# A change to a kernel

A Trainium2 kernel in Tile. Each change is traced through the code before it is run; then its result is given, and at the end why.

## The inputs

From the reference program:

~~~python
D_MODEL = 1024
BATCH = 1
SEQ = 256
DEPTH = 1
PLE_DIM = 256
LRU_WIDTH = D_MODEL
LRU_BLOCKS = 8
LRU_BLOCK = LRU_WIDTH // LRU_BLOCKS
CONV_WIDTH = 4
LRU_C = 8.0
LRU_A_MIN = 0.9
LRU_A_MAX = 0.999
GLA_HEADS = 4
GLA_DK = D_MODEL // 2 // GLA_HEADS
GLA_DV = D_MODEL // GLA_HEADS
GLA_RANK = 16
GLA_TAU = 16.0
GLA_CHUNK = 64
N_EXPERTS = 32
TOP_K = 4
D_FF = D_MODEL
SWIGLU_LIMIT = 7.0
SWIGLU_ALPHA = 1.702
MOE_BLOCK = 128
LN_EPS = 1e-5
RMS_EPS = 1e-5
DEEPNORM_ALPHA = (2.0 * DEPTH) ** 0.25
DEEPNORM_BETA = (8.0 * DEPTH) ** -0.25
IN_WIDTHS = [LRU_WIDTH, LRU_WIDTH, GLA_HEADS * GLA_DK, GLA_HEADS * GLA_DK,
             GLA_HEADS * GLA_DV, GLA_HEADS * GLA_DV, GLA_RANK, D_MODEL, D_MODEL]
IN_TOTAL = int(sum(IN_WIDTHS))
IN_SPLITS = [int(s) for s in np.cumsum(IN_WIDTHS)[:-1]]
kernel_name = "hybrid_rglru_gla_moe_deepnorm_ple"
_first_inputs = setup_inputs
~~~

The reference program's inputs, by name, type and shape:

~~~text
x: float32 [1, 256, 1024]
p: float32 [1, 1, 256, 256]
w_in: float32 [1, 1024, 7184]
conv_w: float32 [1, 4, 1024]
conv_b: float32 [1, 1024]
lru_w_r: float32 [1, 8, 128, 128]
lru_b_r: float32 [1, 1024]
lru_w_i: float32 [1, 8, 128, 128]
lru_b_i: float32 [1, 1024]
lru_lambda: float32 [1, 1024]
gla_w_gate: float32 [1, 16, 512]
gla_b_gate: float32 [1, 512]
gla_norm_g: float32 [1, 256]
w_out: float32 [1, 1024, 1024]
ln1_g: float32 [1, 1024]
ln1_b: float32 [1, 1024]
w_router: float32 [1, 1024, 32]
b_router: float32 [1, 32]
w_up: float32 [1, 32, 1024, 2048]
b_up: float32 [1, 32, 2048]
w_down: float32 [1, 32, 1024, 1024]
b_down: float32 [1, 32, 1024]
ln2_g: float32 [1, 1024]
ln2_b: float32 [1, 1024]
w_ple: float32 [1, 256, 1024]
w_ple_gate: float32 [1, 1024, 1024]
b_ple_gate: float32 [1, 1024]
~~~

## The kernel

This version passes the check below.

~~~python
from contextlib import ExitStack
import concourse.bass as bass
import concourse.tile as tile
from concourse import mybir
from concourse._compat import with_exitstack
from concourse.masks import make_identity
F32 = mybir.dt.float32
F32R = mybir.dt.float32r
BF = mybir.dt.bfloat16
I32 = mybir.dt.int32
U32 = mybir.dt.uint32
AF = mybir.ActivationFunctionType
OP = mybir.AluOpType
PSUM = bass.MemoryType.PSUM
T, D, KD = 256, 1024, 8
H, NE, C = 4, 32, 64
ALPHA = 2.0 ** 0.25
EPS = 1e-5
LIM = 7.0
OFF = 16384.0
COLS = {"xa": 0, "ga": 1024, "q": 2048, "k": 2560, "v": 3072, "go": 4096, "ma": 5136, "mb": 6160}
class Slots:
    def __init__(self, pool, n):
        self.pool, self.free, self.keep, self.held = pool, list(range(n)), 0, {}
    def take(self, name, shape=(2048,), dtype=F32, kept=True):
        if kept:
            self.keep -= 1
        assert self.free, (name, self.keep, list(self.held))
        i = self.free.pop(0)
        self.held[name] = i
        t = self.pool.tile([128, 2048], dtype, name=name, tag=f"slot{i}", bufs=1)
        if len(shape) == 1:
            return t
        letters = "abcd"[:len(shape)]
        return t.rearrange(f"p ({' '.join(letters)}) -> p {' '.join(letters)}", **dict(zip(letters, shape)))
class Stream:
    def __init__(self, nc, slots):
        self.nc, self.slots, self.items, self.next, self.tiles = nc, slots, [], 0, {}
    def add(self, key, src, shape):
        self.items.append((key, src, shape))
    def pump(self, upto=1 << 30):
        while self.next < min(upto, len(self.items)) and len(self.slots.free) > self.slots.keep:
            key, src, shape = self.items[self.next]
            t = self.slots.take("_".join(map(str, key)), shape, kept=False)
            h = shape[0] // 2 if self.next == 0 else shape[0]
            for i in range(0, shape[0], h):
                self.nc.sync.dma_start(t[:, i:i + h], src[:, i:i + h])
            self.tiles[key] = t
            self.next += 1
    def get(self, key):
        return self.tiles[key]
    def done(self, key):
        del self.tiles[key]
        self.give("_".join(map(str, key)))
    def give(self, *names, keep=0):
        self.slots.keep += keep
        for name in names:
            self.slots.free.append(self.slots.held.pop(name))
        self.pump()
@with_exitstack
def hybrid_layer(ctx, tc, x, p, w_in, conv_w, conv_b, lru_w_r, lru_b_r, lru_w_i, lru_b_i, lru_lambda,
                 gla_w_gate, gla_b_gate, gla_norm_g, w_out, ln1_g, ln1_b, w_router, b_router,
                 w_up, b_up, w_down, b_down, ln2_g, ln2_b, w_ple, w_ple_gate, b_ple_gate, out, dbg=None):
    nc = tc.nc
    V, A, G, PE, SP = nc.vector, nc.scalar, nc.gpsimd, nc.tensor, nc.sync
    NS, PLE = 22, 28
    cp = ctx.enter_context(tc.tile_pool(name="cp", bufs=1))
    slots = Slots(ctx.enter_context(tc.tile_pool(name="slots", bufs=1)), NS)
    ps = ctx.enter_context(tc.tile_pool(name="ps", bufs=1, space=PSUM))
    ctx.enter_context(tc.manual_schedule())
    def dump(name, ap):
        if dbg is not None and name in dbg:
            SP.dma_start(dbg[name], ap)
    def pt(tag, shape, name):
        return ps.tile(shape, F32, name=name, tag=tag, bufs={"a": 4, "b": 2, "c": 2}[tag])
    st = Stream(nc, slots)
    take, give = slots.take, st.give
    PIECES = [(n, i) for n, m in (("xa", 4), ("q", 2), ("k", 2), ("v", 4), ("ga", 4), ("ma", 4), ("go", 4)) for i in range(m)]
    PIECES += [("mb", 0), ("mb", 1), ("wo", 0), ("mb", 2), ("wo", 1), ("mb", 3), ("wo", 2), ("wo", 3)]
    w_in_v = w_in[0].rearrange("(k p) c -> p k c", p=128)
    w_out_v = w_out[0].rearrange("(k p) c -> p k c", p=128)
    for n, i in PIECES:
        if n == "wo":
            st.add((n, i), w_out_v[:, 2 * i:2 * i + 2, :], (2, 1024))
        else:
            c0 = COLS[n] + 256 * i
            st.add((n, i), w_in_v[:, :, c0:c0 + 256], (8, 256))
    order = []
    for e in range(NE + 1):
        ups = [] if e == NE else [(("up", e, k), w_up[0, e].rearrange("(k p) c -> p k c", p=128)[:, k:k + 1, :], (1, 2048)) for k in range(KD)]
        dns = [] if e == 0 else [(("dn", e - 1, q), w_down[0, e - 1].rearrange("(q p j) c -> p q j c", p=128, j=2)[:, q, :, :], (2, 1024)) for q in range(4)]
        order += ups[:3] + dns + ups[3:]
        if e == PLE - 1:
            order.append((("ple", 0), w_ple[0].rearrange("(k p) c -> p k c", p=128), (2, 1024)))
    wpg = w_ple_gate[0].rearrange("(k p) c -> p k c", p=128)
    for i in range(4):
        order.append((("pg", i), wpg[:, 2 * i:2 * i + 2, :], (2, 1024)))
    for item in order:
        st.add(*item)
    X = cp.tile([128, 2, D], F32, name="X")
    ident = cp.tile([128, 128], F32, name="ident")
    parT = cp.tile([128, 128], F32, name="parT")
    parTB = cp.tile([128, 128], F32, name="parTB")
    wrt = cp.tile([128, KD, NE], F32, name="wrt")
    bub = cp.tile([128, 2048], BF, name="bub")
    bd = cp.tile([128, D], F32, name="bd")
    iota64 = cp.tile([128, 2, C], F32, name="iota64")
    iota32 = cp.tile([128, NE], F32, name="iota32")
    tri = cp.tile([128, 128], F32, name="tri")
    ones = cp.tile([128, 128], F32, name="ones")
    epsc = cp.tile([128, 1], F32, name="epsc")
    fold = cp.tile([128, NE], F32, name="fold")
    foldb = cp.tile([128, NE], BF, name="foldb")
    csb = cp.tile([128, 2, NE], F32, name="csb")
    xh = take("xh", (KD, T), F32R, kept=False)
    xl = take("xl", (KD, T), F32R, kept=False)
    gw = take("gw", (2, 8, 128), kept=False)
    wr, wi = gw[:, 0], gw[:, 1]
    slots.keep = 6 + 8
    c1 = ctx.enter_context(ExitStack())
    p1 = c1.enter_context(tc.tile_pool(name="p1", bufs=1, side="right"))
    c3 = c1.enter_context(ExitStack())
    p3 = c3.enter_context(tc.tile_pool(name="p3", bufs=1, side="right"))
    par = p3.tile([128, 128], F32, name="par")
    parB = p3.tile([128, 128], F32, name="parB")
    wglr = p3.tile([128, KD, 16], F32, name="wglr")
    wglh = p3.tile([128, KD, 16], F32R, name="wglh")
    wgll = p3.tile([128, KD, 16], F32R, name="wgll")
    wgt = bd[0:16, 0:512]
    mk = p3.tile([128, 6, C], I32, name="mk")
    eye64 = p3.tile([128, C], F32, name="eye64")
    ii = p3.tile([128, C], I32, name="ii")
    jj = p3.tile([128, C], I32, name="jj")
    gt = p3.tile([128, C], I32, name="gt")
    for t in range(2):
        SP.dma_start(X[:, t, :], x[0, t * 128:(t + 1) * 128, :])
    V.memset(par, 0.0)
    V.memset(parB, 0.0)
    V.memset(ones, 1.0)
    V.memset(epsc, EPS)
    make_identity(nc, ident)
    G.iota(ii, pattern=[[1, C]], base=0, channel_multiplier=0)
    G.iota(jj, pattern=[[0, C]], base=0, channel_multiplier=1)
    ROWS = {}
    r0 = 0
    early = ("cw", "cb", "br", "bi", "lam", "bg")
    for name, src, n in (("cw", conv_w[0].rearrange("k (b c) -> (k b) c", c=128), 32),
                         ("cb", conv_b.rearrange("o (b c) -> (o b) c", c=128), 8),
                         ("br", lru_b_r.rearrange("o (b c) -> (o b) c", c=128), 8),
                         ("bi", lru_b_i.rearrange("o (b c) -> (o b) c", c=128), 8),
                         ("lam", lru_lambda.rearrange("o (b c) -> (o b) c", c=128), 8),
                         ("bg", gla_b_gate.rearrange("o (b c) -> (o b) c", c=128), 4),
                         ("ng", gla_norm_g.rearrange("o (b c) -> (o b) c", c=128), 2),
                         ("g1", ln1_g.rearrange("o (b c) -> (o b) c", c=128), 8),
                         ("b1", ln1_b.rearrange("o (b c) -> (o b) c", c=128), 8),
                         ("g2", ln2_g.rearrange("o (b c) -> (o b) c", c=128), 8),
                         ("b2", ln2_b.rearrange("o (b c) -> (o b) c", c=128), 8)):
        ROWS[name] = r0
        r0 += n
        if name in early:
            A.dma_start(par[r0 - n:r0, :], src)
        else:
            if name == "ng":
                r0 = ROWS[name] = 0
                r0 = n
            G.dma_start(parB[r0 - n:r0, :], src)
    st.pump(2)
    SP.dma_start(wr, lru_w_r[0].rearrange("b c d -> c b d"))
    SP.dma_start(wi, lru_w_i[0].rearrange("b c d -> c b d"))
    st.pump(3)
    SP.dma_start(wglr, w_in_v[:, :, 5120:5136])
    SP.dma_start(wgt, gla_w_gate[0])
    st.pump()
    G.memset(tri, 1.0)
    G.affine_select(out=tri, in_=tri, compare_op=OP.is_gt, fill=0.0, base=0, pattern=[[1, 128]], channel_multiplier=-1)
    G.iota(iota64, pattern=[[0, 2], [1, C]], base=-int(OFF), channel_multiplier=0, allow_small_or_imprecise_dtypes=True)
    G.iota(iota32, pattern=[[1, NE]], base=0, channel_multiplier=0, allow_small_or_imprecise_dtypes=True)
    V.tensor_scalar(jj, jj, 63, None, op0=OP.bitwise_and)
    V.tensor_tensor(gt, ii, jj, op=OP.is_gt)
    V.tensor_tensor(eye64, ii, jj, op=OP.is_equal)
    V.tensor_tensor(ii, ii, jj, op=OP.bitwise_xor)
    for lv in range(6):
        V.tensor_scalar(jj, ii, lv, None, op0=OP.logical_shift_right)
        V.scalar_tensor_tensor(mk[:, lv, :], jj, 1, gt, op0=OP.is_equal, op1=OP.mult)
    V.tensor_tensor(fold, ident[:, 0:32], ident[:, 32:64], op=OP.add)
    V.tensor_tensor(fold, fold, ident[:, 64:96], op=OP.add)
    V.tensor_tensor(fold, fold, ident[:, 96:128], op=OP.add)
    V.tensor_copy(foldb, fold)
    yb = vv = FF = None
    def take_yb():
        nonlocal yb
        yb = take("yb", (8, T))
    def take_vv():
        nonlocal vv
        vv = take("vv", (2, D))
    def take_FF():
        nonlocal FF
        FF = take("FF", (H, 4, 128))
        G.memset(FF, 0.0)
    def hold(n):
        slots.keep += n
    def pc(name, i):
        return (parT if name in early else parTB)[:, ROWS[name] + i:ROWS[name] + i + 1]
    W3 = {}
    def split(n):
        if n >= len(PIECES):
            return
        key = PIECES[n]
        w = st.get(key)
        f = w.rearrange("p a b -> p (a b)")
        hi, lo = take(f"whi{n}", dtype=F32R), take(f"wlo{n}", dtype=F32R)
        W3[key] = [t.rearrange("p (a b) -> p a b", a=w.shape[1]) for t in (hi, lo)]
        for s in (slice(0, 1024), slice(1024, 2048)):
            A.activation(hi[:, s], f[:, s], AF.Copy)
            V.tensor_tensor(lo[:, s], f[:, s], hi.bitcast(F32)[:, s], op=OP.subtract)
        st.done(key)
    def split_done(key):
        n = PIECES.index(key)
        give(f"whi{n}", f"wlo{n}", keep=2 if n + 3 < len(PIECES) else 0)
    def w3(key, fn):
        return fn(W3[key][0]), fn(W3[key][1])
    def mm3(o, l, r, ks, first=True, last=True):
        n = [(k, i, j) for i, j in ((0, 0), (0, 1), (1, 0)) for k in ks]
        for m, (k, i, j) in enumerate(n):
            PE.matmul(o, lhsT=l(k)[i], rhs=r(k)[j], start=first and m == 0, stop=last and m == len(n) - 1)
    def xs(k):
        return xh[:, k, :], xl[:, k, :]
    for k2 in range(4):
        px = pt("a", [128, 2, T], "px")
        for t in range(2):
            for k in range(2):
                kk = 2 * k2 + k
                PE.transpose(px[:, k, t * 128:(t + 1) * 128], X[:, t, kk * 128:(kk + 1) * 128], ident)
        sl = slice(2 * k2, 2 * k2 + 2)
        A.activation(xh[:, sl, :], px, AF.Copy)
        V.tensor_tensor(xl[:, sl, :], px, xh.bitcast(F32)[:, sl, :], op=OP.subtract)
    split(0)
    pp = pt("b", [128, 128], "pp")
    PE.transpose(pp, par, ident)
    V.tensor_copy(parT, pp)
    split(1)
    rr, ix, aa, ya = (take(n, (8, T)) for n in ("rr", "ix", "aa", "ya"))
    gk = take("gk", (2, 4, T))
    gc = take("gc", (2, 4, T))
    gq = take("gq", (2, 4, T))
    gd = take("gd", (2, 4, T))
    qT, kT, bc = gk[:, 0], gk[:, 1], gc[:, 0]
    S = gc[:, 1, 0:2].rearrange("p a (b i) -> p (a b) i", i=C)
    zb, ez = gq[:, 0], gd[:, 0]
    lamc = p3.tile([128, 8], F32, name="lamc")
    nlam = p3.tile([128, 8], F32, name="nlam")
    lu = p3.tile([128, 8], F32, name="lu")
    lw = p3.tile([128, 8], F32, name="lw")
    lw2 = p3.tile([128, 8], F32, name="lw2")
    gT = bd[0:16, 512:768]
    lam = parT[:, ROWS["lam"]:ROWS["lam"] + 8]
    def lru_decay():
        V.scalar_tensor_tensor(lu, lam, -1.0, lam, op0=OP.mult, op1=OP.min)
        A.activation(lu, lu, AF.Exp)
        G.tensor_scalar(lw, lu, 2.0, None, op0=OP.add)
    def lru_decay2():
        V.reciprocal(lw, lw)
        G.tensor_tensor(lw, lw, lu, op=OP.mult)
        G.tensor_tensor(lw2, lw, lw, op=OP.mult)
        G.tensor_scalar(lamc, lw2, 1.0 / 19.0, None, op0=OP.mult)
        for m in (17, 15, 13, 11, 9, 7, 5, 3):
            G.tensor_scalar(lamc, lamc, 1.0 / m, None, op0=OP.add)
            G.tensor_tensor(lamc, lamc, lw2, op=OP.mult)
        G.tensor_scalar(lamc, lamc, 1.0, None, op0=OP.add)
        G.tensor_tensor(lamc, lamc, lw, op=OP.mult)
        G.tensor_scalar(nlam, lam, -8.0, 0.0, op0=OP.mult, op1=OP.max)
        G.tensor_scalar(lamc, lamc, 16.0, None, op0=OP.mult)
        G.tensor_tensor(lamc, lamc, nlam, op=OP.add)
        G.tensor_scalar(nlam, lamc, -1.0, None, op0=OP.mult)
    def glr_split():
        A.activation(wglh, wglr, AF.Copy)
        V.tensor_tensor(wgll, wglr, wglh.bitcast(F32), op=OP.subtract)
    def par_late():
        pp = pt("b", [128, 128], "pp")
        PE.transpose(pp, parB, ident)
        V.tensor_copy(parTB, pp)
    def glr():
        pg = pt("b", [128, T], "pg")
        mm3(pg[:16, :], lambda k: (wglh[:, k, :], wgll[:, k, :]), xs, range(KD))
        V.tensor_copy(gT, pg[:16, :])
    def decay1():
        for h2 in range(2):
            pz = pt("b", [128, 2, T], "pz")
            for h in (2 * h2, 2 * h2 + 1):
                PE.matmul(pz[:, h % 2, :], lhsT=wgt[:, h * 128:(h + 1) * 128], rhs=gT, start=True, stop=True)
            for h in (2 * h2, 2 * h2 + 1):
                V.tensor_scalar(zb[:, h, :], pz[:, h % 2, :], pc("bg", h), None, op0=OP.add)
        V.scalar_tensor_tensor(ez, zb, -1.0, zb, op0=OP.mult, op1=OP.min)
    def decay2():
        A.activation(ez, ez, AF.Exp)
    def decay3():
        A.activation(ez, ez, AF.Ln, bias=1.0)
    def decay4():
        V.scalar_tensor_tensor(zb, zb, 0.0, ez, op0=OP.min, op1=OP.subtract)
        for h in range(H):
            V.tensor_tensor_scan(bc[:, h, :], ones[:, 0:1].to_broadcast([128, T]), zb[:, h, :], 0.0, op0=OP.mult, op1=OP.add)
    def clear_bd():
        G.memset(bd, 0.0)
    def late_loads():
        A.dma_start(wrt, w_router[0].rearrange("(k p) e -> p k e", p=128))
        lru["brt"] = p1.tile([1, NE], F32, name="brt")
        A.dma_start(lru["brt"], b_router)
        A.dma_start(bd[:32], b_down[0])
        A.dma_start(bd[32:33], ln1_b)
        A.dma_start(bd[64:65], ln1_g)
        A.dma_start(bd[65:66], ln2_g)
        A.dma_start(bd[66:67], ln2_b)
        A.dma_start(bd[67:68], b_ple_gate)
    xc, QK, lru = {}, {}, {}
    def proj(n, b):
        o = pt("b" if n == "mb" else "a", [128, T], "pj")
        key, c = (n, b // 2), b % 2
        i = PIECES.index(key)
        if c == 0:
            split(i + 2)
        mm3(o, lambda k: w3(key, lambda w: w[:, k, c * 128:(c + 1) * 128]), xs, range(KD))
        if c:
            split_done(key)
        return o
    def conv(b, o):
        t = xc[b] = aa[:, b]
        V.tensor_scalar(t, o, pc("cw", 24 + b), pc("cb", b), op0=OP.mult, op1=OP.add)
        for s in (1, 2, 3):
            V.scalar_tensor_tensor(t[:, s:], o[:, :T - s], pc("cw", (3 - s) * 8 + b), t[:, s:], op0=OP.mult, op1=OP.add)
    def lru_gates(b):
        t = xc.pop(b)
        o = pt("b", [128, 2, T], "lg")
        PE.matmul(o[:, 0, :], lhsT=wr[:, b, :], rhs=t, start=True, stop=True)
        PE.matmul(o[:, 1, :], lhsT=wi[:, b, :], rhs=t, start=True, stop=True)
        A.activation(rr[:, b, :], o[:, 0, :], AF.Sigmoid, bias=pc("br", b))
        A.activation(ix[:, b, :], o[:, 1, :], AF.Sigmoid, bias=pc("bi", b))
        G.tensor_tensor(ix[:, b, :], ix[:, b, :], t, op=OP.mult)
    def lru_exp(bs):
        for b in bs:
            A.activation(aa[:, b, :], rr[:, b, :], AF.Exp, scale=nlam[:, b:b + 1])
    def lru_tanh(bs):
        for b in bs:
            A.activation(rr[:, b, :], rr[:, b, :], AF.Tanh, scale=lamc[:, b:b + 1])
    def lru_sq(h):
        A.activation(ya[:, h], aa[:, h], AF.Square)
    def lru_one(h):
        V.scalar_tensor_tensor(rr[:, h], ya[:, h], 1.0, rr[:, h], op0=OP.add, op1=OP.mult)
    def lru_sqrt(h):
        A.activation(rr[:, h], rr[:, h], AF.Sqrt)
    def lru_in(h):
        V.tensor_tensor(rr[:, h], rr[:, h], ix[:, h], op=OP.mult)
    def lru_scan(bs):
        for b in bs:
            V.tensor_tensor_scan(ya[:, b, :], aa[:, b, :], rr[:, b, :], 0.0, op0=OP.mult, op1=OP.add)
    def half(t, r, s):
        if len(t.shape) == 3:
            t = t.rearrange("p h t -> p (h t)")
        return t.rearrange("p (m r s) -> p m r s", r=2, s=s)[:, :, r, :]
    def lvl_prep(lv):
        s = 1 << lv
        d, k2 = gd[:, lv % 2], gq[:, lv % 2]
        QK[lv] = k2
        ref = half(bc, 0, s)[:, :, s - 1:s].to_broadcast([128, H * T // (2 * s), s])
        G.tensor_tensor(half(d, 0, s), ref, half(bc, 0, s), op=OP.subtract)
        V.tensor_tensor(half(d, 1, s), half(bc, 1, s), ref, op=OP.subtract)
        A.activation(d, d, AF.Exp, scale=1.0 / 16.0)
        G.tensor_tensor(half(k2, 0, s), half(d, 0, s), half(kT, 0, s), op=OP.mult)
        V.tensor_tensor(half(k2, 1, s), half(d, 1, s), half(qT, 1, s), op=OP.mult)
    def gram(l, r):
        o = pt("c", [128, 8, C], "gr")
        for h in range(H):
            for c in range(4):
                PE.matmul(o[64 * (c % 2):64 * (c % 2) + 64, 2 * h + c // 2, :], lhsT=l[:, h, c * C:(c + 1) * C],
                          rhs=r[:, h, c * C:(c + 1) * C], start=True, stop=True)
        return o
    def diag():
        o = gram(kT, qT)
        V.tensor_tensor(S, o, eye64[:, None, :].to_broadcast([128, 8, C]), op=OP.mult)
    def lvl(lv):
        k2 = QK.pop(lv)
        if lv < 6:
            o = gram(k2, k2)
            V.copy_predicated(S, mk[:, lv:lv + 1, :].to_broadcast([128, 8, C]), o)
        elif lv == 6:
            o = pt("c", [128, H, 2, C], "gr6")
            for h in range(H):
                for t in range(2):
                    PE.matmul(o[:64, h, t, :], lhsT=k2[:, h, t * 128:t * 128 + 64], rhs=k2[:, h, t * 128 + 64:t * 128 + 128],
                              start=True, stop=True)
            V.tensor_copy(FF[:64, :, 0:4:3, 64:128], o[:64])
        else:
            o = pt("c", [128, H, 128], "gr7")
            for h in range(H):
                PE.matmul(o[:, h, :], lhsT=k2[:, h, 0:128], rhs=k2[:, h, 128:256], start=True, stop=True)
            A.activation(FF[:, :, 1, :], o, AF.Copy)
    def assemble():
        sv = S.rearrange("p (h t) i -> p h t i", t=2)
        V.tensor_copy(FF[:64, :, 0:4:3, 0:64], sv[:64])
        V.tensor_copy(FF[64:, :, 0:4:3, 64:128], sv[64:])
    def gla_pools():
        c3.close()
        lru["p4"] = c1.enter_context(tc.tile_pool(name="p4", bufs=1, side="right"))
    def load_bu():
        bu = lru["bu"] = take("bu")
        G.memset(bu, 0.0)
    def load_bu2():
        bu = lru["bu"]
        for i in (0, 2, 3):
            A.dma_start(bu[32 * i:32 * i + 32], b_up[0])
    def split_bu(n):
        bu = lru["bu"]
        i, m = divmod(n, 3)
        if m == 0:
            A.activation(bub[(0, 64, 96)[i]:], bu[(0, 64, 96)[i]:], AF.Copy)
        else:
            r, c = slice((64, 96)[i], 128), slice((m - 1) * 1024, m * 1024)
            V.tensor_tensor(bu[r, c], bu[r, c], bub[r, c], op=OP.subtract)
    def router_prep():
        wrb = lru["p4"].tile([128, KD, NE], F32, name="wrb")
        ws = lru["ws"] = lru["p4"].tile([128, 2, NE], F32, name="ws")
        g1, b1 = (parTB[:, ROWS[n]:ROWS[n] + 8, None].to_broadcast([128, KD, NE]) for n in ("g1", "b1"))
        G.tensor_tensor(wrb, wrt, b1, op=OP.mult)
        G.tensor_tensor(wrt, wrt, g1, op=OP.mult)
        for i, w in enumerate((wrt, wrb)):
            V.tensor_reduce(ws[:, i, :], w.rearrange("p k e -> p e k"), axis=mybir.AxisListType.X, op=OP.add)
    def router_prep2():
        o = pt("c", [128, 2, NE], "cs")
        PE.matmul(o[:, 0, :], lhsT=ones, rhs=lru["ws"][:, 0, :], start=True, stop=True)
        PE.matmul(o[:, 1, :], lhsT=ones, rhs=lru["ws"][:, 1, :], start=True, stop=False)
        PE.matmul(o[:, 1, :], lhsT=ones[0:1, :], rhs=lru["brt"], start=False, stop=True)
        V.tensor_copy(csb, o)
    sqs = {}
    def gla_out(h):
        sqs[h] = lru["p4"].tile([128, 2, T], F32, name="sq", tag="sq", bufs=2)
        o = pt("c", [128, 2, T], "go")
        for b in range(2):
            for t in range(2):
                PE.matmul(o[:, b, :], lhsT=vv[:, t, h * 256 + b * 128:h * 256 + b * 128 + 128],
                          rhs=FF[:, h, 2 * t:2 * t + 2, :], start=(t == 0), stop=(t == 1))
        V.tensor_copy(yb[:, 2 * h:2 * h + 2, :], o)
        G.tensor_tensor(sqs[h], yb[:, 2 * h:2 * h + 2, :], yb[:, 2 * h:2 * h + 2, :], op=OP.mult)
    def gla_ms(h):
        if h == 0:
            lru["ms"] = lru["p4"].tile([128, H, 2], F32, name="ms")
        o = pt("c", [128, 2], "ms")
        for t in range(2):
            for b in range(2):
                PE.matmul(o[:, t:t + 1], lhsT=sqs[h][:, b, t * 128:(t + 1) * 128], rhs=ones[:, 0:1], start=(b == 0), stop=(b == 1))
        V.tensor_scalar(lru["ms"][:, h, :], o, 1.0 / 256.0, EPS, op0=OP.mult, op1=OP.add)
    def gla_sqrt():
        A.activation(lru["ms"], lru["ms"], AF.Sqrt)
        V.reciprocal(lru["ms"], lru["ms"])
    def gla_norm(h):
        o = pt("c", [128, T], "ri")
        for t in range(2):
            PE.matmul(o[:, t * 128:(t + 1) * 128], lhsT=lru["ms"][:, h, t:t + 1].to_broadcast([128, 128]), rhs=ident, start=True, stop=True)
        for b in range(2):
            V.scalar_tensor_tensor(yb[:, 2 * h + b, :], yb[:, 2 * h + b, :], pc("ng", b), o, op0=OP.mult, op1=OP.mult)
    def tmp(n, pool, bufs):
        return pool.tile([128, T], F32, name=n, tag="tmp", bufs=bufs)
    def ev_q(b, o):
        V.tensor_scalar(qT[:, b, :], o, 128.0 ** -0.5, None, op0=OP.mult)
    def ev_k(b, o):
        V.tensor_copy(kT[:, b, :], o)
    def ev_ga(b, o):
        gl = tmp("gl", p1, 3)
        A.activation(gl, o, AF.Gelu_apprx_tanh)
        G.tensor_tensor(ya[:, b, :], ya[:, b, :], gl, op=OP.mult)
    def ev_go(b, o):
        sg = tmp("sg", p1, 3)
        A.activation(sg, o, AF.Sigmoid)
        V.tensor_tensor(sg, sg, o, op=OP.mult)
        G.tensor_tensor(yb[:, b, :], yb[:, b, :], sg, op=OP.mult)
    def ev_ma(b, o):
        sg = tmp("sg", p1, 3)
        A.activation(sg, o, AF.Sigmoid)
        G.tensor_tensor(ya[:, b, :], ya[:, b, :], sg, op=OP.mult)
    def ev_mb(b, o):
        sg = lru["p4"].tile([128, T], F32, name="sga", tag="sga", bufs=2)
        A.activation(sg, o, AF.Sigmoid)
        V.tensor_tensor(sg, sg, yb[:, b, :], op=OP.mult)
        V.tensor_tensor(yb[:, b, :], ya[:, b, :], sg, op=OP.add)
        yhl = lru["yhl"]
        A.activation(yhl[:, b % 4, 0], yb[:, b, :], AF.Copy)
        V.tensor_tensor(yhl[:, b % 4, 1], yb[:, b, :], yhl.bitcast(F32)[:, b % 4, 0], op=OP.subtract)
    def vblock(n):
        i, t = divmod(n, 2)
        if t == 0:
            split(PIECES.index(("v", i)) + 2)
        o = pt("a", [128, 256], "pv")
        mm3(o, lambda k: [a[:, t * 128:(t + 1) * 128] for a in xs(k)], lambda k: w3(("v", i), lambda w: w[:, k, :]), range(KD))
        if t:
            split_done(("v", i))
        A.activation(vv[:, t, i * 256:(i + 1) * 256], o, AF.Copy)
    hooks = {}
    def at(i, fn, *args):
        hooks.setdefault(i, []).append((fn, args))
    seq = []
    for n, m in (("xa", 8), ("q", 4), ("k", 4), ("v", 8), ("ga", 8), ("ma", 8), ("go", 8)):
        seq += [(n, b) for b in range(m)]
    h0, h1 = slice(0, 4), slice(4, 8)
    at(0, lru_decay)
    at(1, lru_decay2)
    at(1, glr_split)
    for b in range(8):
        at(b + 3, lru_gates, b)
    at(8, glr)
    at(9, decay1)
    at(9, par_late)
    at(10, give, "gw")
    at(10, hold, 1)
    at(11, lru_exp, range(0, 4))
    at(11, lru_tanh, range(0, 4))
    at(12, lru_exp, range(4, 8))
    at(12, lru_tanh, range(4, 8))
    at(12, decay2)
    at(12, lru_sq, h0)
    at(13, lru_sq, h1)
    at(13, lru_one, h0)
    at(14, decay3)
    at(14, lru_one, h1)
    at(15, take_vv)
    at(15, decay4)
    at(15, lru_sqrt, h0)
    at(16, lru_sqrt, h1)
    at(16, lru_in, h0)
    at(17, lru_in, h1)
    at(17, lru_scan, range(0, 4))
    at(18, lru_scan, range(4, 8))
    at(18, hold, 1)
    at(18, give, "rr", "ix", "aa")
    at(18, lvl_prep, 0)
    at(19, lvl_prep, 1)
    at(20, diag)
    for lv in range(8):
        i = 21 + 4 * lv // 3
        at(i, lvl, lv)
        if lv < 6:
            at(i, lvl_prep, lv + 2)
        if lv == 4:
            at(i, take_FF)
        if lv == 5:
            at(i, assemble)
            at(i, give, "gc", "gd", "gk")
    at(30, hold, 1)
    at(30, give, "gq")
    at(30, gla_pools)
    at(31, take_yb)
    at(11, clear_bd)
    at(14, late_loads)
    for h in range(4):
        at(31 + h, gla_out, h)
        at(33 + h, gla_ms, h)
        at(38 + h, gla_norm, h)
    at(34, hold, 1)
    at(34, give, "vv", "FF")
    at(34, load_bu)
    at(36, load_bu2)
    at(37, gla_sqrt)
    for n in range(7):
        at(39 + n, split_bu, n)
    at(44, router_prep)
    at(46, router_prep2)
    EV = {"xa": conv, "q": ev_q, "k": ev_k, "ga": ev_ga, "ma": ev_ma, "go": ev_go}
    for i, (n, b) in enumerate(seq):
        if n == "v":
            vblock(b)
        else:
            EV[n](b, proj(n, b))
        for fn, args in hooks.pop(i, []):
            fn(*args)
    assert not hooks, hooks
    dump("ya", ya)
    dump("yb", yb)
    slots.keep += 1
    give("bu")
    lru["yhl"] = take("yhl", (4, 2, T), F32R)
    acc = {}
    def y_out(j):
        key = ("wo", j // 2)
        if j % 2 == 0:
            split(PIECES.index(key) + 2)
        for t in range(2):
            for hf in range(2):
                if j == 0:
                    acc[t, hf] = pt("a", [128, 512], "acc")
                mm3(acc[t, hf], lambda j: [lru["yhl"][:, j % 4, i, t * 128:(t + 1) * 128] for i in range(2)],
                    lambda j: w3(key, lambda w: w[:, j % 2, hf * 512:(hf + 1) * 512]), (j,), j == 0, j == 7)
        if j % 2:
            split_done(key)
    warm = lru["p4"].tile([128, 1], F32, name="warm")
    for b in range(0, 10, 2):
        for i in range(2):
            if b < 8:
                ev_mb(b + i, proj("mb", b + i))
        if b == 6:
            A.activation(warm, epsc, AF.Sqrt)
            give("xh", "xl", keep=1)
            nT = take("nT", (KD, T))
            give("ya", "yb")
        for i in range(2):
            if b >= 2:
                y_out(b - 2 + i)
    give("yhl")
    c1.close()
    mw = ctx.enter_context(tc.tile_pool(name="mw", bufs=1, side="right"))
    def stats(src, sb, t, hf):
        V.bn_stats(sb[:, t, hf, :], src[:, t, hf * 512:(hf + 1) * 512])
    def ln_scale(sb, name):
        mv = mw.tile([128, 2, 2], F32, name=name + "m", tag="lnm")
        sc = mw.tile([128, 2, 2], F32, name=name + "c", tag="lnc")
        for t in range(2):
            V.bn_aggr(mv[:, t, :], sb[:, t, :, :])
        A.activation(sc[:, :, 0], mv[:, :, 1], AF.Sqrt, bias=epsc)
        V.reciprocal(sc[:, :, 0], sc[:, :, 0])
        V.scalar_tensor_tensor(sc[:, :, 1], mv[:, :, 0], -1.0, sc[:, :, 0], op0=OP.mult, op1=OP.mult)
        return sc
    sb1 = mw.tile([128, 2, 2, 6], F32, name="sb1")
    for t in range(2):
        for hf in range(2):
            xr = X[:, t, hf * 512:(hf + 1) * 512]
            V.scalar_tensor_tensor(xr, xr, ALPHA, acc[t, hf], op0=OP.mult, op1=OP.add)
            o = pt("c", [128, 4, 128], "tn")
            for k in range(4):
                PE.transpose(o[:, k, :], X[:, t, (4 * hf + k) * 128:(4 * hf + k + 1) * 128], ident)
            A.activation(nT[:, 4 * hf:4 * hf + 4, t * 128:(t + 1) * 128], o, AF.Copy)
    for t in range(2):
        for hf in range(2):
            stats(X, sb1, t, hf)
    lgp = mw.tile([128, T], F32, name="lgp", tag="k1")
    o = pt("b", [128, T], "lgp")
    for k in range(KD):
        j = k % 4
        PE.matmul(o[32 * j:32 * j + 32, :], lhsT=wrt[:, k, :], rhs=nT[:, k, :], start=(k < 4), stop=(k >= 4), tile_position=(0, 32 * j))
    give("nT")
    A.activation(lgp, o, AF.Copy)
    sc1 = ln_scale(sb1, "l1")
    lgs = mw.tile([128, 2, NE], F32, name="lgs")
    lgo = pt("b", [128, 2, NE], "lgt")
    for t in range(2):
        PE.matmul(lgo[:, t, :], lhsT=lgp[:, t * 128:(t + 1) * 128], rhs=fold, start=True, stop=True)
    for t in range(2):
        V.scalar_tensor_tensor(lgs[:, t, :], csb[:, 0, :], sc1[:, t, 1:2], csb[:, 1, :], op0=OP.mult, op1=OP.add)
    for t in range(2):
        V.scalar_tensor_tensor(lgs[:, t, :], lgo[:, t, :], sc1[:, t, 0:1], lgs[:, t, :], op0=OP.mult, op1=OP.add)
    dump("logits", lgs)
    A.activation(X[:, 0, :], X[:, 0, :], AF.Identity, scale=sc1[:, 0, 0:1], bias=sc1[:, 0, 1:2])
    G.tensor_scalar(X[:, 1, :], X[:, 1, :], sc1[:, 1, 0:1], sc1[:, 1, 1:2], op0=OP.mult, op1=OP.add)
    dump("n1", X)
    m8 = mw.tile([128, 2, 8], F32, name="m8")
    i8 = mw.tile([128, 2, 8], U32, name="i8")
    nm = mw.tile([128, 2, 1], F32, name="nm")
    eq = mw.tile([128, 2, NE, 4], F32, name="eq", tag="sgt")
    mask = mw.tile([128, 2, NE], F32, name="mask")
    gate = mw.tile([128, 2, NE], F32, name="gate")
    gs = mw.tile([128, 2], F32, name="gs")
    posb = mw.tile([128, 2, NE], F32, name="posb")
    for t in range(2):
        V.max(m8[:, t, :], lgs[:, t, :])
    for t in range(2):
        V.max_index(i8[:, t, :], m8[:, t, :], lgs[:, t, :])
    for t in range(2):
        V.tensor_tensor(eq[:, t], iota32[:, :, None].to_broadcast([128, NE, 4]), i8[:, t:t + 1, 0:4].to_broadcast([128, NE, 4]), op=OP.is_equal)
    V.tensor_reduce(mask, eq, axis=mybir.AxisListType.X, op=OP.add)
    rk = pt("b", [128, 3, NE], "rk")
    PE.matmul(rk[:, 0, :], lhsT=tri, rhs=mask[:, 0, :], start=True, stop=True)
    PE.matmul(rk[:, 1, :], lhsT=ones, rhs=mask[:, 0, :], start=True, stop=False)
    PE.matmul(rk[:, 1, :], lhsT=tri, rhs=mask[:, 1, :], start=False, stop=True)
    V.tensor_scalar(nm, m8[:, :, 0:1], -1.0, None, op0=OP.mult)
    for t in range(2):
        A.activation(gate[:, t, :], lgs[:, t, :], AF.Exp, bias=nm[:, t, :])
    V.scalar_tensor_tensor(posb, mask, -OFF, rk[:, 0:2, :], op0=OP.mult, op1=OP.add)
    dump("posb", posb)
    cnt = mw.tile([128, NE], F32, name="cnt")
    def gates():
        o = pt("b", [128, NE], "cn")
        PE.matmul(o, lhsT=ones, rhs=mask[:, 0, :], start=True, stop=False)
        PE.matmul(o, lhsT=ones, rhs=mask[:, 1, :], start=False, stop=True)
        V.tensor_copy(cnt, o)
        for t in range(2):
            V.scalar_tensor_tensor(gate[:, t, :], gate[:, t, :], 1.0, mask[:, t, :], op0=OP.mult, op1=OP.mult, accum_out=gs[:, t:t + 1])
        V.reciprocal(gs, gs)
        for t in range(2):
            V.tensor_scalar(gate[:, t, :], gate[:, t, :], gs[:, t:t + 1], None, op0=OP.mult)
        dump("gate", gate)
    XE = {}
    xe0 = mw.tile([128, KD, C], F32, name="xe0")
    def gather_start(g):
        oh = mw.tile([128, 2, 4, C], F32, name="oh", tag="oh")
        for i in ((0,), (1, 2, 3)) if g == 0 else ((0, 1, 2, 3),):
            e, n = 4 * g + i[0], len(i)
            for t in range(2):
                V.tensor_tensor(oh[:, t, i[0]:i[0] + n], iota64[:, 0:1, :].to_broadcast([128, n, C]),
                                posb[:, t, e:e + n, None].to_broadcast([128, n, C]), op=OP.is_equal)
        if g:
            gather_take(g)
        return oh
    def gather_take(g):
        XE[g] = take(f"xe{g}", (KD, T))
    def gather_mm(oh, xe, k2, i0=0, i1=4):
        c0 = xe.shape[2] - (i1 - i0) * C
        for k in (2 * k2, 2 * k2 + 1):
            o = pt("c", [128, 256], "ga")[:, :(i1 - i0) * C]
            for t in range(2):
                PE.matmul(o, lhsT=X[:, t, k * 128:(k + 1) * 128], rhs=oh[:, t, i0:i1], start=(t == 0), stop=(t == 1))
            d = xe[:, k, c0:]
            if k % 2:
                A.activation(d, o, AF.Identity, scale=pc("g1", k), bias=pc("b1", k))
            else:
                V.tensor_scalar(d, o, pc("g1", k), pc("b1", k), op0=OP.mult, op1=OP.add)
    def up_start(sel):
        gu = [pt("a", [128, 512], "gu0"), pt("a", [128, 512], "gu1")]
        for a in range(2):
            for hf in range(2):
                PE.matmul(gu[a][64 * hf:64 * hf + 64, :], lhsT=sel, rhs=bub[:, a * 1024 + hf * 512:a * 1024 + hf * 512 + 512],
                          start=True, stop=False, tile_position=(0, 64 * hf))
        return gu
    def up_mm(gu, xk, w, last, parts=(0, 1)):
        for a in parts:
            for hf in range(2):
                PE.matmul(gu[a][64 * hf:64 * hf + 64, :], lhsT=xk, rhs=w[:, (a - parts[0]) * 1024 + hf * 512:(a - parts[0]) * 1024 + hf * 512 + 512],
                          start=False, stop=last, tile_position=(0, 64 * hf))
    mo = None
    def swiglu(gu):
        gc, uc, sg = mo[:, 0], mo[:, 1], mo[:, 2]
        V.tensor_scalar(gc, gu[0], LIM, None, op0=OP.min)
        A.activation(sg, gc, AF.Sigmoid, scale=1.702)
        V.tensor_scalar(uc, gu[1], LIM, -LIM, op0=OP.min, op1=OP.max)
        V.scalar_tensor_tensor(uc, uc, 1.0, gc, op0=OP.add, op1=OP.mult)
        V.tensor_tensor(uc, uc, sg, op=OP.mult)
        return uc
    def act_T(act):
        aT = mo[:, 3].rearrange("p (q i) -> p q i", q=4)
        o = pt("b", [128, 4, 128], "aTp")
        for q in range(4):
            c, j = divmod(q, 2)
            PE.transpose(o[:, q, :], act[:, c * 256 + j:(c + 1) * 256:2], ident)
        A.activation(aT, o, AF.Copy)
        return aT
    def down_mm(o, aT, q, w, js=(0, 1)):
        hf, c = divmod(q, 2)
        for j in js:
            for dh in range(2):
                PE.matmul(o[64 * dh:64 * dh + 64, :], lhsT=aT[:, 2 * c + j, hf * 64:hf * 64 + 64],
                          rhs=w[:, j - js[0], dh * 512:(dh + 1) * 512], start=(q == 0 and j == 0), stop=(q == 3 and j == 1),
                          tile_position=(0, 64 * dh))
    def y_evac(o, y, par):
        for dh in range(2):
            src, dst = o[64 * dh:64 * dh + 64, :], y[64 * par:64 * par + 64, dh * 512:(dh + 1) * 512]
            if dh:
                V.tensor_copy(dst, src)
            else:
                A.activation(dst, src, AF.Copy)
    def scatter_mat(cols, n):
        sg = mw.tile([128, 2, 2, C], F32, name="sgt", tag="sgt")
        for t in range(2):
            for i in range(n):
                pos, gt = cols(i, t)
                V.tensor_scalar(sg[:, t, i, :], iota64[:, 0, :], pos, gt, op0=OP.is_equal, op1=OP.mult)
        se = mw.tile([128, T], F32, name="se", tag="se", bufs=2)
        o = pt("b", [128, T], "sp")
        for t in range(2):
            PE.transpose(o[:64 * n, t * 128:(t + 1) * 128], sg[:, t, 0:n, :], ident)
        A.activation(se[:64 * n], o[:64 * n], AF.Copy)
        return se
    z = None
    def scatter(y, se, t, n, first=False):
        for dh in range(2):
            o = pt("c", [128, 512], "sc")
            PE.matmul(o, lhsT=se[:64 * n, t * 128:(t + 1) * 128], rhs=y[:64 * n, dh * 512:(dh + 1) * 512], start=True, stop=True)
            if first:
                V.tensor_copy(z[:, t, dh * 512:(dh + 1) * 512], o)
                continue
            V.tensor_tensor(z[:, t, dh * 512:(dh + 1) * 512], z[:, t, dh * 512:(dh + 1) * 512], o, op=OP.add)
    def bc_row(r, dh):
        o = pt("c", [128, 512], "bc")
        PE.matmul(o, lhsT=ident[64:68, 64 + r:65 + r].to_broadcast([4, 128]), rhs=bd[64:68, dh * 512:(dh + 1) * 512], start=True, stop=True)
        return o
    def z_init():
        gtT = mw.tile([33, T], F32, name="gtT", tag="k1")
        V.memset(gtT, ALPHA)
        o = pt("b", [32, T], "gtp")
        for t in range(2):
            PE.transpose(o[:, t * 128:(t + 1) * 128], gate[:, t, :], ident)
        V.tensor_copy(gtT[:32, :], o)
        for dh in range(2):
            sl = slice(dh * 512, (dh + 1) * 512)
            for t in range(2):
                o = pt("c", [128, 512], "zb")
                PE.matmul(o, lhsT=gtT[:, t * 128:(t + 1) * 128], rhs=bd[:33, sl], start=True, stop=True)
                V.tensor_tensor(z[:, t, sl], z[:, t, sl], o, op=OP.add)
            o = bc_row(0, dh)
            for t in range(2):
                w = mo[:, 0]
                V.scalar_tensor_tensor(w, X[:, t, sl], ALPHA, o, op0=OP.mult, op1=OP.mult)
                V.tensor_tensor(z[:, t, sl], z[:, t, sl], w, op=OP.add)
    late = {}
    def late_take():
        late["pp"] = take("pp", (2, 4, T))
        late["ple"], late["gb2"] = take("ple", (2, D)), take("gb2", (2, D))
        G.dma_start(late["pp"][:, 0, 0:2], p[0, 0].rearrange("(t p) c -> p t c", p=128))
    def ple_mm():
        ple, gb2, pt2, pTt = late["ple"], late["gb2"], late["pp"][:, 0, 0:2], late["pp"][:, 1, 0:2]
        o = pt("b", [128, 2, T], "ppT")
        for kk in range(2):
            for t in range(2):
                PE.transpose(o[:, kk, t * 128:(t + 1) * 128], pt2[:, t, kk * 128:(kk + 1) * 128], ident)
        V.tensor_copy(pTt, o)
        w = st.get(("ple", 0))
        for t in range(2):
            for dh in range(2):
                o = pt("c", [128, 512], "pl")
                for kk in range(2):
                    PE.matmul(o, lhsT=pTt[:, kk, t * 128:(t + 1) * 128], rhs=w[:, kk, dh * 512:(dh + 1) * 512], start=(kk == 0), stop=(kk == 1))
                A.activation(ple[:, t, dh * 512:(dh + 1) * 512], o, AF.Copy)
        st.done(("ple", 0))
        for r in range(2):
            for dh in range(2):
                A.activation(gb2[:, r, dh * 512:(dh + 1) * 512], bc_row(1 + r, dh), AF.Copy)
    EX, PAIR = {}, {}
    y2 = None
    def up_slot(e, k):
        g, i = divmod(e, 4)
        if k == 0:
            EX[e] = {"gu": up_start(foldb[:, e:e + 1].to_broadcast([128, 64]))}
        up_mm(EX[e]["gu"], XE[g][:, k, i * C:(i + 1) * C] if e else xe0[:, k, :], st.get(("up", e, k))[:, 0, :], k == KD - 1)
        st.done(("up", e, k))
        if k == KD - 1:
            EX[e]["act"] = swiglu(EX[e]["gu"])
    def mid(e):
        EX[e]["aT"] = act_T(EX[e]["act"])
        if e % 2 == 0:
            PAIR[e // 2] = (y2[:, e // 2 % 2],
                            scatter_mat(lambda i, t: (posb[:, t, e + i:e + i + 1], gate[:, t, e + i:e + i + 1]), 2))
    def down(e):
        o = pt("b", [128, 512], "dn")
        for q in range(4):
            down_mm(o, EX[e]["aT"], q, st.get(("dn", e, q)))
            st.done(("dn", e, q))
        y_evac(o, PAIR[e // 2][0], e % 2)
        del EX[e]
    def overflow():
        ov = take("ov", (2, 1024))
        xb = mw.tile([128, NE], F32, name="xb")
        cum = mw.tile([128, NE], F32, name="cum")
        sta = mw.tile([128, NE], F32, name="sta")
        sel = mw.tile([128, NE], F32, name="sel")
        tmo = mw.tile([128, NE], F32, name="tmo")
        ctr = mw.tile([128, 1], F32, name="ctr")
        sc = mw.tile([128, 8], F32, name="osc")
        ti = mw.tile([1, 2], I32, name="ti")
        V.tensor_scalar(xb, cnt, 64.0, None, op0=OP.is_gt)
        for c in (128.0, 192.0):
            V.scalar_tensor_tensor(xb, cnt, c, xb, op0=OP.is_gt, op1=OP.add)
        V.tensor_tensor_scan(cum, ones[:, 0:NE], xb, 0.0, op0=OP.mult, op1=OP.add)
        V.tensor_tensor(sta, cum, xb, op=OP.subtract)
        V.memset(ctr, -1.0)
        V.tensor_copy(ti[:, 0:1], cum[0:1, NE - 1:NE])
        n = nc.values_load(ti[0:1, 0:1], min_val=0, max_val=15)
        def dot(a, o):
            V.scalar_tensor_tensor(tmo, a, 1.0, sel, op0=OP.mult, op1=OP.mult, accum_out=o)
        with tc.If(n > 0):
            with tc.For_i(0, n, 1):
                V.tensor_scalar(ctr, ctr, 1.0, None, op0=OP.add)
                V.tensor_scalar(sel, sta, ctr, None, op0=OP.is_le)
                V.scalar_tensor_tensor(sel, cum, ctr, sel, op0=OP.is_gt, op1=OP.mult)
                dot(iota32, sc[:, 0:1])
                V.tensor_copy(ti[:, 1:2], sc[0:1, 0:1])
                er = nc.values_load(ti[0:1, 1:2], min_val=0, max_val=NE - 1, engines=[mybir.EngineType.SP])
                dot(sta, sc[:, 1:2])
                V.tensor_tensor(sc[:, 1:2], ctr, sc[:, 1:2], op=OP.subtract)
                V.tensor_scalar(sc[:, 1:2], sc[:, 1:2], 64.0, 64.0, op0=OP.mult, op1=OP.add)
                for t in range(2):
                    dot(posb[:, t, :], sc[:, 2 + t:3 + t])
                    V.tensor_tensor(sc[:, 2 + t:3 + t], sc[:, 2 + t:3 + t], sc[:, 1:2], op=OP.subtract)
                    dot(gate[:, t, :], sc[:, 4 + t:5 + t])
                dot(fold, sc[:, 6:7])
                selb = mw.tile([128, C], BF, name="selb")
                V.tensor_copy(selb, sc[:, 6:7].to_broadcast([128, C]))
                oh = mw.tile([128, 2, C], F32, name="oho")
                for t in range(2):
                    V.tensor_scalar(oh[:, t], iota64[:, 0, :], sc[:, 2 + t:3 + t], None, op0=OP.is_equal)
                xo = ov[:, 1, 0:512].rearrange("p (k c) -> p k c", k=KD)
                for k2 in range(4):
                    gather_mm(oh[:, :, None, :], xo, k2, 0, 1)
                gu = up_start(selb)
                def wload(src):
                    w = ov[:, 0]
                    SP.dma_start(w, src)
                    return w
                for k in range(KD):
                    for a in range(2):
                        w = wload(w_up[0, bass.ds(er, 1), k * 128:(k + 1) * 128, a * 1024:(a + 1) * 1024].rearrange("o p c -> p (o c)"))
                        up_mm(gu, xo[:, k, :], w, k == KD - 1, (a,))
                aT = act_T(swiglu(gu))
                y = y2[:, 1]
                se = scatter_mat(lambda i, t: (sc[:, 2 + t:3 + t], sc[:, 4 + t:5 + t]), 1)
                o = pt("b", [128, 512], "dn")
                dnv = w_down[0].rearrange("e (q p j) c -> e q j p c", p=128, j=2)
                for q in range(4):
                    for j in range(2):
                        w = wload(dnv[bass.ds(er, 1), q, j].rearrange("o p c -> p (o c)"))
                        down_mm(o, aT, q, w.rearrange("p (j c) -> p j c", j=1), (j,))
                y_evac(o, y, 0)
                for t in range(2):
                    scatter(y, se, t, 1)
        give("ov")
    def gate_split(i):
        w = st.get(("pg", i))
        hi, lo = take(f"pgh{i}", (2, D), F32R), take(f"pgl{i}", (2, D), F32R)
        WG[i] = hi, lo
        for j in range(2):
            A.activation(hi[:, j], w[:, j], AF.Copy)
        return lambda en: [en.tensor_tensor(lo[:, j], w[:, j], hi.bitcast(F32)[:, j], op=OP.subtract) for j in range(2)]
    sb2 = mw.tile([128, 2, 2, 6], F32, name="sb2")
    mv2 = mw.tile([128, 2, 2], F32, name="mv2")
    WG = {}
    def norm2(t):
        for hf in range(2):
            stats(z, sb2, t, hf)
        V.bn_aggr(mv2[:, t, :], sb2[:, t, :, :])
        A.activation(mv2[:, t, 1:2], mv2[:, t, 1:2], AF.Sqrt, bias=epsc)
        for hf in range(2):
            sl = slice(hf * 512, (hf + 1) * 512)
            V.scalar_tensor_tensor(z[:, t, sl], z[:, t, sl], mv2[:, t, 0:1], late["gb2"][:, 0, sl], op0=OP.subtract, op1=OP.mult)
        V.reciprocal(mv2[:, t, 1:2], mv2[:, t, 1:2])
        for hf in range(2):
            sl = slice(hf * 512, (hf + 1) * 512)
            V.scalar_tensor_tensor(z[:, t, sl], z[:, t, sl], mv2[:, t, 1:2], late["gb2"][:, 1, sl], op0=OP.mult, op1=OP.add)
    def trans2(t):
        for hf in range(2):
            o = pt("b", [128, 4, 128], "t2")
            for k in range(4):
                PE.transpose(o[:, k, :], z[:, t, (4 * hf + k) * 128:(4 * hf + k + 1) * 128], ident)
            d = [h[:, 4 * hf:4 * hf + 4, t * 128:(t + 1) * 128] for h in h2]
            A.activation(d[0], o, AF.Copy)
            V.tensor_tensor(d[1], o, h2[0].bitcast(F32)[:, 4 * hf:4 * hf + 4, t * 128:(t + 1) * 128], op=OP.subtract)
    def gate_start(tag, *chunks):
        for t, c0, c1 in chunks:
            o = pgs[t, c0, c1] = pt(tag, [128, c1 - c0], "pg")
            PE.matmul(o, lhsT=ident[64:68, 67:68].to_broadcast([4, 128]), rhs=bd[64:68, c0:c1], start=True, stop=False)
    def gate_mm(i, j, *chunks):
        for k in range(KD):
            for t, c0, c1 in chunks:
                PE.matmul(pgs[t, c0, c1], lhsT=h2[i][:, k, t * 128:(t + 1) * 128], rhs=WG[k // 2][j][:, k % 2, c0:c1],
                          start=False, stop=((i, j) == (0, 1) and k == KD - 1))
    def finish(n, t, c0, c1):
        sg = mo[:, n, :c1 - c0]
        A.activation(sg, pgs[t, c0, c1], AF.Sigmoid)
        V.tensor_tensor(sg, sg, late["ple"][:, t, c0:c1], op=OP.mult)
        V.tensor_tensor(z[:, t, c0:c1], z[:, t, c0:c1], sg, op=OP.add)
        SP.dma_start(out[0, t * 128:(t + 1) * 128, c0:c1], z[:, t, c0:c1])
    oh = gather_start(0)
    for k2 in range(4):
        gather_mm(oh, xe0, k2, 0, 1)
    for e in range(NE):
        g = e // 4
        for k in range(KD):
            if k == 0:
                hold(3 * (e == 0) + (e in (2, 13)) + (e % 4 == 2 and e < NE - 4) + 3 * (e == PLE - 2))
                if e == 1:
                    y2 = take("y2", (2, D))
                if e == 3:
                    z = take("z", (2, D))
                if e == 8:
                    z_init()
                if e == PLE - 1:
                    late_take()
                if e == PLE:
                    ple_mm()
            if e == 0 and k == KD - 1:
                mo = take("mo", (4, 512))
            up_slot(e, k)
            if e == 0 and k == 1:
                gates()
            if e and k == 1:
                mid(e - 1)
            if e and k == 2:
                down(e - 1)
                if e == 14:
                    overflow()
            if e > 2 and e % 2 and k in (4, 5):
                scatter(*PAIR[e // 2 - 1], k - 4, 2, e == 3)
            if e == 0 and k == KD - 1:
                gather_take(0)
                for k2 in range(4):
                    gather_mm(oh, XE[0], k2, 1, 4)
            if e % 4 == 3 and e < NE - 1:
                if k == 0:
                    oh = gather_start(g + 1)
                if k % 2:
                    gather_mm(oh, XE[g + 1], k // 2)
            if e % 4 == 3 and k == KD - 1:
                give(f"xe{g}")
    slots.keep = 0
    pgs = {}
    c0, c1 = ((0, 0, 512), (0, 512, 1024)), ((1, 0, 512), (1, 512, 768), (1, 768, 1024))
    gate_start("a", *c0, *c1[:2])
    mid(NE - 1)
    warm = mw.tile([128, 1], F32, name="warm2")
    A.activation(warm, epsc, AF.Sqrt)
    down(NE - 1)
    h2 = [take(n, (KD, T), F32R) for n in ("h2h", "h2l")]
    scatter(*PAIR[NE // 2 - 1], 0, 2)
    gate_split(0)(G)
    norm2(0)
    lo1 = gate_split(1)
    scatter(*PAIR[NE // 2 - 1], 1, 2)
    trans2(0)
    lo1(V)
    gate_split(2)(G)
    gate_split(3)(G)
    dump("z", z)
    norm2(1)
    gate_mm(0, 0, *c0)
    gate_mm(1, 0, *c0)
    trans2(1)
    gate_mm(0, 1, *c0)
    gate_start("c", c1[2])
    for n, c in enumerate(c0):
        finish(n, *c)
    for n, c in enumerate(c1):
        for i, j in ((0, 0), (1, 0), (0, 1)):
            gate_mm(i, j, c)
        finish((2 + n) % 4, *c)
_INS = ['x', 'p', 'w_in', 'conv_w', 'conv_b', 'lru_w_r', 'lru_b_r', 'lru_w_i', 'lru_b_i', 'lru_lambda',
        'gla_w_gate', 'gla_b_gate', 'gla_norm_g', 'w_out', 'ln1_g', 'ln1_b', 'w_router', 'b_router',
        'w_up', 'b_up', 'w_down', 'b_down', 'ln2_g', 'ln2_b', 'w_ple', 'w_ple_gate', 'b_ple_gate']
_OUTS = [((1, 256, 1024), 'float32')]
def kernel(**inputs):
    import numpy as _np
    import concourse.bacc as _bacc
    import concourse.tile as _tile
    from concourse import mybir as _mybir
    from concourse.bass_utils import run_bass_kernel_spmd as _run
    nc = _bacc.Bacc("TRN2", target_bir_lowering=False, num_devices=1)
    arrays, args = {}, []
    for name in _INS:
        a = _np.ascontiguousarray(inputs[name])
        arrays[f"in_{name}_dram"] = a
        args.append(nc.dram_tensor(f"in_{name}_dram", a.shape, _mybir.dt.from_np(a.dtype), kind="ExternalInput").ap())
    for i, (shape, dtype) in enumerate(_OUTS):
        dt = _mybir.dt.from_np(_np.dtype(dtype))
        args.append(nc.dram_tensor(f"out_{i}_dram", shape, dt, kind="ExternalOutput").ap())
    with _tile.TileContext(nc) as tc:
        hybrid_layer(tc, *args)
    r = _run(nc, [arrays], core_ids=[0])
    got = tuple(r.results[0][f"out_{i}_dram"] for i in range(len(_OUTS)))
    return got[0]
~~~

## The check

Each version is built for the chip and then run in the instruction-level simulator with its race detector on. The run must end, and the outputs must be finite and agree with the reference within bounds. A version can fail by a data race, a semaphore race, a deadlock, NaN or inf, wrong values, a read of memory that it has not written, or a refusal by the build. The simulator fills memory that was never written with NaN and refuses most reads of bytes that still belong to an earlier tile. Tile gives a tile its slot at its first write; tiles of one tag take their slots in the order in which the code first writes them, while other ready work may be reordered; a deadlock over slots is found when the kernel is built. The race detector takes semaphore waits and drains, with what follows from them, as order. Queue order serves between TensorE's matmuls and transposes, except in the row-tile case below; on another engine it does not order a compute instruction's write after an earlier compute instruction's read, whatever the distance. It also counts as data races, when nothing orders them, two engines on one PSUM bank and 32-partition quadrant, reads included; two matmuls from different row tiles of one tiling mode into one bank and quadrant; and two Pool instructions in which different Q7 cores both read or both write the same 16 partitions, the cores being counted from each operand's start partition. A wait on an engine's compute instruction covers its earlier compute instructions. Most reads of SBUF or PSUM bytes last written under another tensor's name are refused, padding included.

## Change 1, to the kernel above

~~~diff
--- before.py
+++ after.py
@@ -698,12 +698,12 @@
     def gather_take(g):
         XE[g] = take(f"xe{g}", (KD, T))
     def gather_mm(oh, xe, k2, i0=0, i1=4):
-        c0 = xe.shape[2] - (i1 - i0) * C
+        c0 = min(i0 * C, xe.shape[2] - C)
         for k in (2 * k2, 2 * k2 + 1):
             o = pt("c", [128, 256], "ga")[:, :(i1 - i0) * C]
             for t in range(2):
                 PE.matmul(o, lhsT=X[:, t, k * 128:(k + 1) * 128], rhs=oh[:, t, i0:i1], start=(t == 0), stop=(t == 1))
-            d = xe[:, k, c0:]
+            d = xe[:, k, c0:c0 + (i1 - i0) * C]
             if k % 2:
                 A.activation(d, o, AF.Identity, scale=pc("g1", k), bias=pc("b1", k))
             else:
@@ -893,7 +893,7 @@
                         w = wload(w_up[0, bass.ds(er, 1), k * 128:(k + 1) * 128, a * 1024:(a + 1) * 1024].rearrange("o p c -> p (o c)"))
                         up_mm(gu, xo[:, k, :], w, k == KD - 1, (a,))
                 aT = act_T(swiglu(gu))
-                y = y2[:, 1]
+                y = y2[:, 0]
                 se = scatter_mat(lambda i, t: (sc[:, 2 + t:3 + t], sc[:, 4 + t:5 + t]), 1)
                 o = pt("b", [128, 512], "dn")
                 dnv = w_down[0].rearrange("e (q p j) c -> e q j p c", p=128, j=2)
@@ -957,7 +957,7 @@
         g = e // 4
         for k in range(KD):
             if k == 0:
-                hold(3 * (e == 0) + (e in (2, 13)) + (e % 4 == 2 and e < NE - 4) + 3 * (e == PLE - 2))
+                hold(3 * (e == 0) + (e in (2, NE - 2)) + (e % 4 == 2 and e < NE - 4) + 3 * (e == PLE - 2))
                 if e == 1:
                     y2 = take("y2", (2, D))
                 if e == 3:
@@ -977,14 +977,16 @@
                 mid(e - 1)
             if e and k == 2:
                 down(e - 1)
-                if e == 14:
-                    overflow()
-            if e > 2 and e % 2 and k in (4, 5):
-                scatter(*PAIR[e // 2 - 1], k - 4, 2, e == 3)
+            if e > 2 and e % 2 and k in (3, 4):
+                scatter(*PAIR[e // 2 - 1], k - 3, 2, e == 3)
+            if e == NE - 1 and k == 4:
+                assert st.next == len(st.items)
+                overflow()
             if e == 0 and k == KD - 1:
                 gather_take(0)
+            if (e, k) in ((0, 7), (1, 3), (1, 7)):
                 for k2 in range(4):
-                    gather_mm(oh, XE[0], k2, 1, 4)
+                    gather_mm(oh, XE[0], k2, e + k // 7, e + k // 7 + 1)
             if e % 4 == 3 and e < NE - 1:
                 if k == 0:
                     oh = gather_start(g + 1)
~~~

### Trace

1. Hunks in order.
 - `gather_mm`: `c0` and the end of the destination slice `d`. It touches the `xe` column index, PSUM tag "c" and the operand `oh[:, t, i0:i1]`.
 - `overflow`: `y` moves from `y2[:, 1]` to `y2[:, 0]`.
 - `hold`: one reserved slot moves from e = 13 to e = 30.
 - Main loop: `scatter` moves from k in (4, 5) to (3, 4). `overflow()` moves from e = 14, k = 2 to e = 31, k = 4, behind an assert.
 - The gather into `XE[0]` changes from one call over i = 1..3 to three calls of one expert each, at (0,7), (1,3) and (1,7).

2. The new `c0 = min(i0 * C, xe.shape[2] - C)`, tried on every kind of caller. For `xe0` the shape is (128, 8, 64) and i0 = 0, so min(0, 0) = 0 and the slice is 0:64. For `XE[g]`, g >= 1, i0 = 0 and i1 = 4, so min(0, 192) = 0 and the slice is 0:256, equal to the PSUM width 4*64. For `xo` in the overflow loop, shape[2] = 64, giving 0:64. For `XE[0]` with one expert, i0 = 1, 2, 3 would give 64, 128, 192, each 64 wide, matching `o` of 64 columns. The index arithmetic is right for each argument it might get, and the operands stay SBUF for `oh` and `X` and PSUM for `o`.

3. Which arguments does the split gather pass? The line is `gather_mm(oh, XE[0], k2, e + k // 7, e + k // 7 + 1)` under `if (e, k) in ((0, 7), (1, 3), (1, 7))`. By hand:
 - (0,7): 0 + 7 // 7 = 1, so i0 = 1, i1 = 2, columns 64:128, expert 1.
 - (1,3): 1 + 3 // 7 = 1 + 0 = 1, so i0 = 1, i1 = 2, columns 64:128, expert 1 again.
 - (1,7): 1 + 7 // 7 = 2, so i0 = 2, i1 = 3, columns 128:192, expert 2.
 The value 3 never comes up. Columns 192:256 of `XE[0]` are not written by these calls.

4. Does another line write `XE[0][:, :, 192:256]`? `gather_start(0)` only builds `oh`, since `if g:` skips the take. `gather_take(0)` only makes the tile. The call before the loop writes `xe0`. The calls at `e % 4 == 3` write `XE[g + 1]`, which at e = 3 is `XE[1]`. There is no memset on the tile. Nothing writes those columns.

5. Are they read? `up_slot(3, k)`: `g, i = divmod(3, 4)` = (0, 3), and since e is nonzero the operand is `XE[0][:, k, 192:256]`. It is `lhsT` of the four matmuls in `up_mm` for each k = 0..7. So at e = 3, k = 0 TensorE reads 64 columns in 128 partitions that were never written under `xe0`'s group tile.

6. What do those bytes hold? `XE[0]` comes from `take("xe0", (KD, T))`, a tile of tag `slot{i}`, with i popped from the front of `free`. `st.pump` fills every free slot beyond `keep`, and `give` appends to the back, so the 22 slots have been cycled through w_in pieces, splits and expert weights long before e = 0, k = 7. The slot's earlier owner is some such tile under another name. The simulator refuses this matmul read of bytes last written under another tensor's name. Were the slot somehow fresh, it would be NaN of unwritten memory. Either way it is a read without a write, on every schedule, whatever the routing of the inputs.

7. The repeated gather of expert 1 at (1,3): does it collide with expert 1's matmuls? `up_slot(1, 0..3)` has read columns 64:128 at k = 0..3, and later k's read them after the rewrite. Tile tracks both directions (read then write, write then read) and emits the waits. `oh` is still the g = 0 tile until `gather_start(1)` at e = 3, k = 0, so the rewritten values equal the old ones. Redundant but harmless.

8. Slots around the moved `overflow`. At e = 31, k = 4, the lasting holders are `mo`, `y2`, `z`, `pp`, `ple`, `gb2` and `xe7`, seven; one is reserved for `ov`, leaving 14 of 22. Items not yet done are up 5..7 of expert 31 (3), dn of expert 31 (4) and pg (4), eleven. Eleven fit in 14, and each `done` pumps, so `st.next == len(st.items)` holds, given that `keep` stood at 0 before e = 30. The reservations show this: +3 at e = 0 covers `mo`, `XE[0]`, `y2`; +1 at e = 2 covers `z`; each +1 at e % 4 == 2 covers the next `xe`; +3 at e = 26 covers `late_take`. `take("ov")` then finds a free slot.

9. Is `y2[:, 0]` free for overflow? `PAIR[e // 2]` uses `y2[:, e // 2 % 2]`. At e = 31, pair 15 owns `y2[:, 1]`, into which `down(30)` wrote at k = 2. Pair 14 owns `y2[:, 0]`, and its last scatters run at k = 3 (t = 0) and k = 4 (t = 1), both in front of `overflow()` in the code. So the half is spent, and the move to index 0 fits the new place. The tag "se" has two buffers: pair 14, pair 15, then overflow's, which reuses pair 14's after its last read. Pair 15's stays intact for the scatters after the loop.

10. PSUM and `mo` at the new place. Expert 31's `gu` holds two of the four "a" banks and overflow's `gu` takes the other two. `mo` is idle: expert 30's `aT` was consumed by `down(30)` at k = 2 and expert 31's `swiglu` comes at k = 7. These hold together.

11. Scatter one k earlier: at e = 3, k = 3, `z` was taken at k = 0 and `first` writes it by copy; `PAIR[0]` was completed by `down(1)` at e = 2, k = 2. `z_init` at e = 8 adds afterwards. That closes in order.

12. Weighing: the overflow move is consistent in slots, banks and buffers. The split gather omits expert 3's columns, because the expression yields 1, 1, 2. The first matmul of expert 3 then reads bytes of an earlier tile in that slot. This is certain and comes before any value comparison. The forecast is a refused read.

Verdict before the run: it reads memory that it has not written, or goes out of bounds (chance of passing: 3 in 100).

### Result

The version read memory that it had not written, or went out of bounds.

~~~text
RuntimeError: Attempt to read data for sbuf tensor xe0_2831 (id: 236) accessed memory that's potentially conflicting with
  - up_0_6_2295 (line 31, id: 181)
~~~

## Trying a fix

Step 3 found it: the indices come out 1, 1, 2. The refused read is of slot tile `xe0_2831` (id 236), its columns 192:256 never written; `up_0_6_2295` (line 31, id 181) is the slot's earlier tile. The index must run 1, 2, 3.

~~~diff
--- before.py
+++ after.py
@@ -987,5 +987,5 @@
             if (e, k) in ((0, 7), (1, 3), (1, 7)):
                 for k2 in range(4):
-                    gather_mm(oh, XE[0], k2, e + k // 7, e + k // 7 + 1)
+                    gather_mm(oh, XE[0], k2, 2 * e + k // 7, 2 * e + k // 7 + 1)
             if e % 4 == 3 and e < NE - 1:
                 if k == 0:
~~~

`2 * e + k // 7` gives 1, 2 and 3 at (0,7), (1,3) and (1,7), so columns 64:256 are all written, each expert's before its `up_slot`; `oh` lives until e = 3. The number of calls and the PSUM tag stay the same. The remaining risk is the moved `overflow`, whose run the refusal may have hidden; 7 held slots, 11 items and `ov` make 19 of 22. A pass is likely. Chance of passing: 88 in 100.

The patched version passed the check.

The run confirms that the patched index clears the refusal and that the moved `overflow()` builds behind its assert; the patched version was not run on a chip. The patch cures the fault: each of experts 1, 2 and 3 is gathered before its `up_slot`. It gives up no part of the change. No run tested the other hunks alone, and none shows whether the inputs entered the overflow loop, so those are not proven separately.

## Why change 1 failed

The deciding rule is that most reads of SBUF or PSUM bytes last written under another tensor's name are refused; the stated check gives it, and the refusal applies it. Before the change, one call with `k2, 1, 4` for each `k2` right after `gather_take(0)` protected these columns, since its `c0` was 256 - 192 = 64 and the slice ran to the tile's end.

A chip (not run) would be harmed: it would multiply leftover weights of expert 0 as if they were expert 3's tokens, giving wrong output for the first 64 tokens that chose expert 3 (any later ones go through `overflow()`, which gathers its own tokens).

The trace in hindsight. Steps 3 and 5 decided the case, and recounted, both hold. Step 6 named no single earlier owner; the message supplied one, an expert weight as that step allowed. Step 8 took a reserve count of 0 before e = 30 on a tally of the `hold` terms without working through the opening value. The patched version keeps the assert and the moved `overflow()` and passes, so the assert holds, though its slack of three slots means that the pass does not pin the count at 0. Step 12 is wrong that the first matmul of expert 3 reads the unwritten bytes: the first ones are those of `up_start`, which read `foldb` and `bub`, and the reads of `XE[0]` begin with `up_mm` after them.

To carry over. When one call over a range is split into several calls whose index is computed from loop variables, evaluate the index at every listed trip and check that the union covers the old range before each part's first reader.
